# A change to a kernel

A Trainium2 kernel in Tile. Each change is traced through the code before it is run; then its result is given, and at the end why.

## The inputs

From the reference program:

~~~python
D_MODEL = 1024
BATCH = 1
SEQ = 1024
DEPTH = 1
DEC_BATCH = 8
DEC_SEQ = 8
PAST_LEN = 2048
PAGE_SIZE = 128
SB_HEADS = 8
SB_HEAD_DIM = 64
SB_WIDTH = SB_HEADS * SB_HEAD_DIM
Q_BLOCK = 128
SB_BIAS_HI = -6.0
SB_BIAS_LO = -11.0
RET_HEADS = 4
RET_QK_DIM = 128
RET_V_DIM = 256
RET_QK_WIDTH = RET_HEADS * RET_QK_DIM
RET_V_WIDTH = RET_HEADS * RET_V_DIM
RET_CHUNK = 128
ROPE_BASE = 10000.0
D_FF = 2816
NORM_EPS = 1e-6
POOL_NUM = 5
POOL_DEN = 4
IN_WIDTH = 3 * SB_WIDTH + 2 * RET_QK_WIDTH + 2 * RET_V_WIDTH + 2 * D_MODEL
kernel_name = 'stickbreak_retention_hybrid_step'
F32 = jnp.float32
_drawn_inputs = setup_inputs
def setup_inputs(seed: int = 0) -> dict:
    key = jax.random.key(seed)
    ks = jax.random.split(key, 32)
    n_pages = PAST_LEN // PAGE_SIZE
    n_used = DEC_BATCH * n_pages
    n_pool = (n_used * POOL_NUM) // POOL_DEN
    def w(k, shape, fan_in):
        return jax.random.normal(k, shape, F32) * (fan_in ** -0.5)
    def gain(k, dim):
        return 1.0 + 0.02 * jax.random.normal(k, (DEPTH, dim), F32)
    page_table = jax.random.permutation(ks[5], n_pool)[:n_used].reshape(DEC_BATCH, n_pages).astype(jnp.int32)
    sb_bias = (jnp.linspace(SB_BIAS_HI, SB_BIAS_LO, SB_HEADS, dtype=F32)[None, :]
               + 0.1 * jax.random.normal(ks[21], (DEPTH, SB_HEADS), F32))
    return {
        'x_prompt': jax.random.normal(ks[0], (BATCH, SEQ, D_MODEL), F32),
        'x_sample': jax.random.normal(ks[1], (DEC_BATCH, DEC_SEQ, D_MODEL), F32),
        'cache_k': jax.random.normal(ks[2], (DEPTH, n_pool, PAGE_SIZE, SB_HEADS, SB_HEAD_DIM), F32),
        'cache_v': jax.random.normal(ks[3], (DEPTH, n_pool, PAGE_SIZE, SB_HEADS, SB_HEAD_DIM), F32),
        'state_ret': jax.random.normal(ks[4], (DEPTH, DEC_BATCH, RET_HEADS, RET_QK_DIM, RET_V_DIM), F32),
        'page_table': page_table,
        'g_ffn1_pre': gain(ks[6], D_MODEL),
        'w_ffn1_gu': w(ks[7], (DEPTH, D_MODEL, 2 * D_FF), D_MODEL),
        'w_ffn1_down': w(ks[8], (DEPTH, D_FF, D_MODEL), D_FF),
        'g_ffn1_post': gain(ks[9], D_MODEL),
        'g_mix_pre': gain(ks[10], D_MODEL),
        'w_in': w(ks[11], (DEPTH, D_MODEL, IN_WIDTH), D_MODEL),
        'sb_bias': sb_bias,
        'ret_gn_g': gain(ks[12], RET_V_WIDTH),
        'w_sb_out': w(ks[13], (DEPTH, SB_WIDTH, D_MODEL), SB_WIDTH),
        'w_ret_out': w(ks[14], (DEPTH, RET_V_WIDTH, D_MODEL), RET_V_WIDTH),
        'w_o': w(ks[15], (DEPTH, D_MODEL, D_MODEL), D_MODEL),
        'g_mix_post': gain(ks[16], D_MODEL),
        'g_ffn2_pre': gain(ks[17], D_MODEL),
        'w_ffn2_gu': w(ks[18], (DEPTH, D_MODEL, 2 * D_FF), D_MODEL),
        'w_ffn2_down': w(ks[19], (DEPTH, D_FF, D_MODEL), D_FF),
        'g_ffn2_post': gain(ks[20], D_MODEL),
    }
def setup_inputs(seed=0):
    import zlib
    import numpy as np
    out = dict(_drawn_inputs(seed))
    spreads = {}
    factors = {'g_ffn1_post': 3.889,
     'ret_gn_g': 11.274,
     'g_mix_post': 11.009,
     'g_ffn2_pre': 19.286,
     'g_ffn2_post': 36.031,
     'cache_k': 4.668,
     'cache_v': 3.713,
     'sb_bias': 4.122,
     'w_sb_out': 3.578}
    for name, (base, spread) in spreads.items():
        noise = np.random.default_rng([zlib.crc32(name.encode()), seed]).standard_normal(out[name].shape)
        drawn = base * np.exp(spread * noise) if base else spread * noise
        out[name] = __import__('jax').numpy.asarray(drawn.astype(out[name].dtype))
    for name, factor in factors.items():
        out[name] = (out[name] * factor).astype(out[name].dtype)
    return out
~~~

## The kernel

This version passes the check below. Parts that the changes do not touch are left out, as marked.

~~~python
import math
from contextlib import ExitStack
from functools import partial
from itertools import chain
import concourse.bass as bass
import concourse.tile as tile
from concourse import mybir
from concourse._compat import with_exitstack
from concourse.masks import make_identity
F32 = mybir.dt.float32
F32R = mybir.dt.float32r
I32 = mybir.dt.int32
AF = mybir.ActivationFunctionType
ALU = mybir.AluOpType
PSUM = bass.MemoryType.PSUM
DRAM = bass.MemoryType.DRAM
P = 128
# ... lines 18 to 21 left out
TP = 1024
TD = 64
T = TP + TD
CH = [(0, 384), (384, 384), (768, 320)]
TOK = [(128 * i, min(128, T - 128 * i)) for i in range(9)]
NB = 8
# ... lines 28 to 30 left out
RH = 4
RC = 256
EPS = 1e-6
# ... lines 34 to 50 left out
class Trunk:
    def __init__(self, ctx, tc, io):
        self.ctx, self.tc, self.nc, self.io = ctx, tc, tc.nc, io
# ... lines 54 to 64 left out
    def t(self, pool, shape, tag, dtype=F32, bufs=None):
        kw = {} if bufs is None else {"bufs": bufs}
        return pool.tile(shape, dtype, tag=tag, name=self.nm(tag), **kw)
    def bank(self, tag):
        bufs = {"pa": 2, "pb": 2, "pc": 3, "pm": 1}[tag]
        return self.t(self.psum, [P, 512], tag, bufs=bufs)
    def hi(self, dst, src):
        return self.nc.scalar.activation(dst, src, AF.Copy)
    def lo(self, dst, src, hi, eng=None):
        (eng or self.nc.vector).tensor_tensor(dst, src, hi.bitcast(F32), op=ALU.subtract)
# ... lines 75 to 80 left out
        before = {}
# ... lines 82 to 93 left out
    def mm3(self, ps, wh, wl, xh, xl, first, last, more=False):
# ... lines 95 to 101 left out
    def unit(self, src, pool=None, sfx="", eng=None, raw=None):
# ... lines 103 to 125 left out
        nc, io = self.nc, self.io
# ... lines 127 to 131 left out
        self.ident = self.t(cp, [P, P], "ident")
        make_identity(nc, self.ident)
        self.ones = self.t(cp, [P, P], "ones")
# ... lines 135 to 169 left out
        io = self.io
# ... lines 171 to 182 left out
    def parts(self, u, b, src, k=slice(None), eng=None):
# ... lines 184 to 189 left out
        for b, src in zip((B11, B12, B21, B22), (q11, q12, q21, q22)):
# ... lines 191 to 256 left out
    def x_scale(self, pl, ss, at):
# ... lines 258 to 260 left out
        sv = ss.rearrange("p (j q) -> p j q", q=2)
# ... lines 262 to 283 left out
        at = [(0, P), (P, P)]
# ... lines 285 to 302 left out
        tiles = list(self.token_tiles(o0, T - o0))
# ... lines 304 to 335 left out
    def squares(self, pl, src, n, kn, ks=None, width=320):
        nc = self.nc
        for d in range(kn):
            if d == 0:
                a = self.t(pl, [P, width], "acc")
            sq = self.t(pl, [P, width], "sq", bufs=2 if width < 512 else 4) if d else a
            nc.scalar.activation(sq[:, :n], src[:, d, :n], AF.Square)
            if d:
                nc.vector.tensor_tensor(a[:, :n], a[:, :n], sq[:, :n], op=ALU.add)
        return a
# ... lines 346 to 348 left out
    def square_rows(self, pl, src, n, kn, out, width):
        nc = self.nc
        w, at = self.rows_at(n)
        for d in range(kn):
            sq = self.t(pl, [P, width], "sq", bufs=2)
# ... lines 354 to 376 left out
        w, at = self.rows_at(n)
# ... lines 378 to 384 left out
        w, at = self.rows_at(n)
        for j, o in enumerate(at):
            self.nc.tensor.matmul(out[:, o : o + w], self.ones[:w, :], dg[:w, j, :w], start=True, stop=True)
    def rstd(self, pl, a, n, kn, tag):
        out = self.bank(tag)
        with self.tc.high_priority():
            w, at = self.rows_at(n)
            self.row_sums(a, out, w, at, n)
            self.spread(self.diagonals(pl, n, kn, out), n, out)
        return out
# ... lines 395 to 472 left out
    def swiglu_hidden(self, w, u, n):
# ... lines 474 to 484 left out
        def parts(c, h):
# ... lines 486 to 509 left out
        nc.scalar.activation(p1, px[:, :n], AF.Copy)
        py = self.bank("pb")
        product(py, "S2", T2)
        tt(u2, py[:, :n], p1, op=ALU.add)
        pw = self.bank("pa")
        product(pw, "S3", T3)
        tt(p7, pw[:, :n], u2, op=ALU.add)
        pz = self.bank("pb")
        product(pz, "S1", T1)
        tt(p7, pz[:, :n], p7, op=ALU.add)
# ... lines 520 to 525 left out
        tt(c21, pw[:, :n], u2, op=ALU.add)
        tt(h1, h1, c21, op=ALU.mult)
        parts(slice(0, n), h1)
        product(pz, "S4", B22, False, True, True)
        tt(h2, pz[:, :n], u2, op=ALU.add)
        nc.scalar.activation(h2, h2, AF.Silu)
        tt(h2, h2, p7, op=ALU.mult)
        parts(slice(n, 2 * n), h2)
        yield hh, hl
    def right(self):
        yc = ExitStack()
        with self.tc.using_default_side("right"):
            y = [self.t(self.pool(f"y{p}", yc), [P, KD, 2 * n], f"y{p}") for p, (o, n) in enumerate(PASSES)]
# ... lines 539 to 550 left out
    def ffn(self, q, y, wgu, wdown, chunks, side, begin):
        nc = self.nc
        with self.fctx as ctx:
# ... lines 554 to 558 left out
            def down(p, g, dw, hid):
                o0 = PASSES[p][0]
                for o, n in chunks[p] if p or g + 2 < NF else ((0, 256), (256, 256)):
                    c = slice(o - o0, o - o0 + n)
                    for d in range(KD):
                        dd = slice(d * P, (d + 1) * P)
                        ps = self.bank("pc")
                        for j, ((wh, wl), (hh, hl)) in enumerate(zip(dw, hid)):
# ... lines 567 to 570 left out
                        else:
                            nc.vector.tensor_tensor(y[p][:, d, c], y[p][:, d, c], ps[:, :n], op=ALU.add)
            for p, (o, n) in enumerate(PASSES):
                before = None
                for g in range(0, NF, 2):
# ... lines 576 to 584 left out
                    for i, gen in enumerate(gens):
# ... lines 586 to 601 left out
                    sums = self.late_sums(q)
                before()
    def gates_out(self, specs, pool=None):
        nc, io = self.nc, self.io
        ws = [self.unit(self.cols(io["w_in"][0], cb * P), pool=pool if i > 3 else None, sfx="g" if i > 3 else "",
                        eng=nc.gpsimd if pool else None)
              for i, (cb, _, _) in enumerate(specs)]
        for c, (o, n) in enumerate(CH):
            for (wh, wl), (cb, row, silu) in zip(ws, specs):
                ps = self.bank("pa")
# ... lines 612 to 618 stand in the diff
                nc.sync.dma_start(row[:, o : o + n], g[:, :n])
                yield
    def gate_steps(self, specs, after=None):
        nc, io = self.nc, self.io
        ws = [self.unit(self.cols(io["w_in"][0], cb * P)) for cb, _, _ in specs]
        yield
        for c, (o, n) in enumerate(CH):
            for (wh, wl), (_, row, _) in zip(ws, specs):
                ps = self.bank("pa")
                for k in range(KD):
# ... lines 629 to 635 stand in the diff
            if after is not None:
                after(c)
    def fill(self, k=1, after=None):
        if after is None and len(self.marks) >= BEHIND:
            after = self.marks[-BEHIND]
        while self.tiles and len(self.live) < 2:
            gen = self.tiles.pop(0)
            next(gen)
            self.live.append(gen)
# ... lines 645 to 656 left out
    def ret_prep(self, c):
# ... lines 658 to 668 left out
        def parts():
            for k in range(KD):
                self.hi(h[:, k, :n], lf[:, k, :n])
                self.lo(l[:, k, :n], lf[:, k, :n], h[:, k, :n])
                yield
        self.prep.append(parts())
# ... lines 675 to 677 left out
    def ret_steps(self, d):
        nc, io = self.nc, self.io
        wh, wl = self.unit(self.cols(io["w_ret_out"][0], d * P), eng=nc.gpsimd)
        yield
        for c, (o, n) in enumerate(CH):
            while len(self.prep) > 2 - c:
                self.prep_step()
            ps = self.bank("pa")
            for k in range(KD):
# ... lines 687 to 693 stand in the diff
                yield
    def through(self, gen, k, other=None):
        due = 0.0
        for _ in gen:
            due += k
            self.prep_step()
            while due >= 1.0:
                due -= 1.0
                if other is None or next(other, self) is self:
                    self.fill(1)
    def prompt_sb(self):
        nc, io = self.nc, self.io
        win = io["w_in"][0]
        with ExitStack() as ctx:
# ... lines 708 to 716 left out
            nc.vector.tensor_scalar(biasn, bias, -1.0, None, op0=ALU.mult)
            lanes = (slice(0, 64), slice(64, 128))
            heads = {}
            def proj(p):
                qs = [self.t(qp, [P, TP], "qs", F32R, bufs=3) for e in range(2)]
                kh = [self.t(qp, [P, TP], "kh", F32R, bufs=3) for e in range(2)]
                kl = [self.t(qp, [P, TP], "kl", F32R, bufs=3) for e in range(2)]
# ... lines 724 to 726 left out
                def ev_q(c, o, n, ps):
                    m = min(n, TP - o)
                    for e in range(2):
                        self.hi(qs[e][lanes[e], o : o + m], ps[lanes[e], :m])
                        self.lo(qs[e][lanes[1 - e], o : o + m], ps[lanes[e], :m], qs[e][lanes[e], o : o + m])
                    if m < n:
                        nc.scalar.activation(self.qdec[:, p, :], ps[:, m:n], AF.Copy)
                def natural(src, c, o, n):
                    pt = self.bank("pc")
                    for j in range(3):
                        w = min(P, n - j * P)
                        nc.tensor.transpose(pt[:w, j * P : (j + 1) * P], src[:, j * P : j * P + w], self.ident)
                    return pt
                def out_rows(pt, c, o, n, rows_out, new):
                    st = self.t(sp, [P, 384], "nat", bufs=1)
                    w = 3 if c < 2 else 2
                    nc.scalar.activation(st[:, : w * P], pt[:, : w * P], AF.Copy)
                    dst = rows_out[0, 0].rearrange("(a q) h d -> q a (h d)", q=P)
                    nc.sync.dma_start(dst[:, o // P : o // P + w, p * P : (p + 1) * P],
                                        st[:, : w * P].rearrange("q (a x) -> q a x", x=P))
                    if c == 2:
                        nc.scalar.activation(new[:64, p * P : (p + 1) * P], pt[:64, 256:384], AF.Copy)
                    return st
                def ev_k(c, o, n, ps):
                    m = min(n, TP - o)
                    kf = self.t(sp, [P, 384], "kf", bufs=1)
                    nc.scalar.activation(kf[:, :n], ps[:, :n], AF.Copy)
                    for e in range(2):
                        a, b = lanes[e], lanes[1 - e]
                        self.hi(kh[e][a, o : o + m], ps[a, :m])
                        self.lo(kl[e][a, o : o + m], ps[a, :m], kh[e][a, o : o + m])
                        nc.gpsimd.dma_start(kh[e][b, o : o + m], kh[e][a, o : o + m])
                        nc.gpsimd.dma_start(kl[e][b, o : o + m], kl[e][a, o : o + m])
                    out_rows(natural(kf, c, o, n), c, o, n, io["k_rows_prompt"], self.knew)
                def ev_v(c, o, n, ps):
                    vf = self.t(sp, [P, 384], "kf", bufs=1)
                    nc.scalar.activation(vf[:, :n], ps[:, :n], AF.Copy)
                    pt = natural(vf, c, o, n)
                    w = 3 if c < 2 else 2
                    out_rows(pt, c, o, n, io["v_rows_prompt"], self.vnew)
                    pv = pt[:, : w * P].rearrange("q (a e d) -> q a e d", e=2, d=64)
                    a0 = o // P
                    for e in range(2):
                        self.hi(vs[e][:, a0 : a0 + w, 0:64], pv[:, :, e, :])
                        self.lo(vs[e][:, a0 : a0 + w, 64:128], pv[:, :, e, :], vs[e][:, a0 : a0 + w, 0:64])
# ... lines 772 to 774 left out
                for x, ev in enumerate((ev_q, ev_k, ev_v)):
                    nxt = self.unit(cols[x + 1]) if x < 2 else None
                    for c, (o, n) in enumerate(CH):
# ... lines 778 to 789 left out
            def head(h):
                qs, kh, kl, vs = heads.pop(h)
                for c in range(4):
                    ats = [None] * (c // 2 + 1)
                    def weights(bt, g, w, half, ats=ats):
                        if ats[g] is None:
                            ats[g] = [self.t(ap_, [P, 4, 256], "at", F32R, bufs=5) for x in range(2)]
                        tp = self.bank("pc")
                        for j in range(w):
                            nc.tensor.transpose(tp[:, j * P : (j + 1) * P], bt[:, j * P : (j + 1) * P], self.ident)
                        tv = tp[:, : w * P].rearrange("q (j x) -> q j x", x=P)
                        ah = ats[g][0][:, :w, half * P : (half + 1) * P]
                        self.hi(ah, tv)
                        self.lo(ats[g][1][:, :w, half * P : (half + 1) * P], tv, ah)
                    def values(c=c, ats=ats):
                        po = self.bank("pm")
                        last = 2 * c + 1
                        for j in range(last + 1):
                            lo = 0 if j < last else P
# ... lines 809 to 818 left out
                    for half in range(2):
# ... lines 820 to 822 left out
                        for g in range(i // 4, -1, -1):
# ... lines 824 to 831 left out
                            pt = self.t(bp, [P, 516], "pt", bufs=2)
# ... lines 833 to 864 left out
    def decode_sb(self):
        nc, io = self.nc, self.io
# ... lines 867 to 870 left out
        with ExitStack() as ctx:
# ... lines 872 to 897 left out
            qd = self.t(kp_, [P, 2, 576], "qd", F32R)
# ... lines 899 to 902 left out
            def logits(g, ats):
# ... lines 904 to 910 left out
                def stick(z, w, left, masked=None):
                    pt = self.t(dp, [P, 516], "pt", bufs=2)
# ... lines 913 to 961 left out
                def product(bt, ps, b2, j, m, kth, ktl):
# ... lines 963 to 966 left out
                    if m == 3:
                        tmp = self.t(dp, [64, 512], "ztmp", bufs=1)
                        nc.scalar.activation(tmp, ps[64:128, :], AF.Copy)
                        nc.vector.tensor_tensor(
                            bt[b2 * 64 : b2 * 64 + 64, :].rearrange("q (h x i) -> q h i x", h=2, i=2),
                            ps[0:64, :].rearrange("q (h i x) -> q h i x", h=2, i=2),
                            tmp.rearrange("q (h i x) -> q h i x", h=2, i=2), op=ALU.add)
# ... lines 974 to 979 left out
                for j in range(NG - 1, -1, -1):
                    bt = self.t(dp, [P, 512], "bt", bufs=2)
                    for b2 in range(2):
# ... lines 983 to 985 left out
                        for m in range(4):
                            tp = self.bank("pc")
                            for i in range(4):
                                nc.tensor.transpose(tp[:, i * P : (i + 1) * P],
                                                    kp[i // 2][:, (i % 2) * 512 + m * P : (i % 2) * 512 + (m + 1) * P],
                                                    self.ident)
                            kth = self.t(kp_, [P, 512], "kth", F32R, bufs=3)
                            ktl = self.t(kp_, [P, 512], "ktl", F32R, bufs=3)
                            self.hi(kth, tp)
                            self.lo(ktl, tp, kth)
# ... lines 996 to 1010 left out
            def values(g, ats):
# ... lines 1012 to 1016 left out
                for b2 in range(2):
                    po = self.bank("pm")
                    late = []
                    for j in range(NG, -1, -1):
                        for i in range(4 if j < NG else 1):
# ... lines 1022 to 1028 left out
                            self.hi(vh, src)
                            self.lo(vl, src, vh)
# ... lines 1031 to 1037 left out
                    nc.scalar.activation(tmp, po[64:128, :], AF.Copy)
                    nc.vector.tensor_tensor(od[b2 * 64 : b2 * 64 + 64, :], po[0:64, :], tmp, op=ALU.add)
                tp = self.bank("pc")
                for m in range(4):
                    nc.tensor.transpose(tp[:, m * P : (m + 1) * P], od[:, m * P : (m + 1) * P], self.ident)
                for e in range(2):
                    ln = slice(64 * e, 64 * e + 64)
                    for m in range(4):
                        src = tp[ln, m * P : (m + 1) * P].rearrange("q (b x) -> q b x", x=64)
                        src = src[:, :, (2 * m + e) * 8 : (2 * m + e) * 8 + 8]
                        dst = ost[ln, m, g * 16 : g * 16 + 16].rearrange("q (b t) -> q b t", t=8)
                        nc.vector.tensor_copy(dst, src)
# ... lines 1050 to 1072 left out
            nc.sync.dma_start(self.osT.rearrange("(m q) t -> q m t", q=P)[:, :, TP:T], ost)
    def retention(self):
        nc, io = self.nc, self.io
        win = io["w_in"][0]
        gam = [1.0 - 2.0 ** (-5 - h) for h in range(RH)]
        with ExitStack() as ctx:
            rp = self.pool("ret", ctx)
            cos = self.t(rp, [P, T], "cos")
            sin = self.t(rp, [P, T], "sin")
            nc.sync.dma_start(cos, io["c_cos"])
# ... lines 1083 to 1110 stand in the diff
                                                       self.gain["ret_gn_g"][:, gk : gk + 1], rs[:, :n],
                                                       op0=ALU.mult, op1=ALU.mult)
                    nc.vector.tensor_tensor(oc[:, :, :n], oc[:, :, :n], gs[:, :, :n], op=ALU.mult)
                    nc.sync.dma_start(self.orT[r * 256 : (r + 1) * 256, o : o + n].rearrange(
                        "(v q) t -> q v t", q=P), oc[:, :, :n])
                def ev_rope(full):
                    def ev(c, o, n, ps):
                        xs = self.t(rp, [P, 384], "rxs", bufs=2)
                        dst = full[:, o : o + n]
                        nc.scalar.activation(xs[0:64, :n], ps[64:128, :n], AF.Copy)
                        nc.scalar.activation(xs[64:128, :n], ps[0:64, :n], AF.Copy)
                        nc.vector.tensor_tensor(dst, ps[:, :n], cos[:, o : o + n], op=ALU.mult)
                        nc.vector.tensor_tensor(xs[:, :n], xs[:, :n], sin[:, o : o + n], op=ALU.mult)
                        nc.vector.tensor_tensor(dst, dst, xs[:, :n], op=ALU.add)
                    return ev
                def ev_v(vt):
                    def ev(c, o, n, ps):
                        m = min(n, TP - o)
                        vf = self.t(rp, [P, 384], "rxs", bufs=2)
                        nc.scalar.activation(vf[:, :n], ps[:, :n], AF.Copy)
                        pt = self.bank("pc")
                        for j in range(3):
                            w = min(P, n - j * P)
                            nc.tensor.transpose(pt[:w, j * P : (j + 1) * P], vf[:, j * P : j * P + w], self.ident)
                        a, w = o // P, m // P
                        pv = pt[:, : w * P].rearrange("q (a x) -> q a x", x=P)
                        dh = vh[:, a : a + w, vt * P : (vt + 1) * P]
# ... lines 1138 to 1144 stand in the diff
                for vt in range(2):
                    self.dense(self.unit(self.cols(win, 2560 + r * 256 + vt * P)), self.u, "pa", ev_v(vt))
                self.all(self.gates_out([self.g_gates[2 * r]]))
                self.all(self.gates_out([self.g_gates[2 * r + 1]]))
                def sample_states(b0):
                    s0 = self.t(rp, [P, 2, 256], "s0", bufs=2)
                    nc.sync.dma_start(s0, io["state_ret"][0, b0 : b0 + 2, r].rearrange("b d v -> d b v"))
                    pS = self.bank("pm")
                    for j in range(2):
# ... lines 1154 to 1163 stand in the diff
                pz = self.bank("pb")
                nc.tensor.matmul(pz[:64, :64], kf[:, TP:T], qf[:, TP:T], start=True, stop=True)
                sd = self.t(rp, [64, 64], "sd")
                nc.vector.tensor_tensor(sd, pz[:64, :64], ddec, op=ALU.mult)
                qm = self.t(rp, [P, 576], "qm")
                nc.gpsimd.memset(qm, 0.0)
# ... lines 1170 to 1181 stand in the diff
                    cs = slice(m * RC, (m + 1) * RC)
                    parts = []
                    for nm_, full in (("rqh", qf), ("rkh", kf)):
                        h = self.t(rp, [P, RC], nm_, F32R, bufs=2)
                        l = self.t(rp, [P, RC], nm_ + "l", F32R, bufs=2)
                        self.hi(h, full[:, cs])
                        self.lo(l, full[:, cs], h)
                        parts.append((h, l))
                    (qh, ql), (kh, kl) = parts
                    pt = self.bank("pc")
                    kdh = self.t(rp, [P, 2, P], "kdh", F32R, bufs=2)
                    kdl = self.t(rp, [P, 2, P], "kdl", F32R, bufs=2)
                    for s in range(2):
                        nc.tensor.transpose(pt[:, s * P : (s + 1) * P],
                                            kf[:, m * RC + s * P : m * RC + (s + 1) * P], self.ident)
                        dk = rk[:, r, s : s + 1]
                        nc.scalar.activation(kdh[:, s, :], pt[:, s * P : (s + 1) * P], AF.Copy, scale=dk)
                        nc.vector.scalar_tensor_tensor(kdl[:, s, :], pt[:, s * P : (s + 1) * P], dk,
                                                       kdh[:, s, :].bitcast(F32), op0=ALU.mult, op1=ALU.subtract)
                    pz = self.bank("pb")
# ... lines 1202 to 1215 stand in the diff
                        self.hi(qdh, qd)
                        self.lo(qdl, qd, qdh)
                    po = self.bank("pb")
                    for vt in range(2):
                        vc = slice(vt * P, (vt + 1) * P)
                        out = po[:, vt * RC : (vt + 1) * RC]
                        for s in range(2):
                            a = 2 * m + s
                            cc = slice(s * RC, (s + 1) * RC)
# ... lines 1225 to 1228 left out
                    finish(po.rearrange("q (v c) -> q v c", v=2), m * RC, RC)
                    pS = self.bank("pm")
                    for s in range(2):
                        a = 2 * m + s
                        self.mm3(pS[:, :256], kdh[:, s, :], kdl[:, s, :], vh[:, a, :], vl[:, a, :], s == 0, s == 1)
                    nst = self.t(rp, [P, 256], "rst", bufs=2)
                    if m == 0:
                        nc.vector.tensor_copy(nst, pS[:, :256])
                    else:
                        nc.vector.scalar_tensor_tensor(nst, st, gam[r] ** RC, pS[:, :256], op0=ALU.mult, op1=ALU.add)
                    st = nst
                    if m < last:
                        sh = self.t(rp, [P, 256], "rsh", F32R)
                        sl = self.t(rp, [P, 256], "rsl", F32R)
                        self.hi(sh, st)
                        self.lo(sl, st, sh)
                    else:
                        nc.sync.dma_start(io["ret_state_prompt"][0, 0, r], st)
                    sample_states(2 * m)
                on = self.t(rp, [64, 256], "odn")
                nc.scalar.activation(on, po_s[:64, :256], AF.Copy)
                pt = self.bank("pc")
                for vt in range(2):
                    self.last = nc.tensor.transpose(pt[:, vt * 64 : (vt + 1) * 64], on[:, vt * P : (vt + 1) * P],
                                                    self.ident[:64, :64]).ins
                finish(pt[:, :128].rearrange("q (v c) -> q v c", v=2), TP, TD)
    def mixer_in(self, ends, done):
        nc, io = self.nc, self.io
        with ExitStack() as ctx:
            self.gstage = self.pool("gst", ctx)
            self.g_gates = [(28 + d, self.grT[d * P : (d + 1) * P, :], True) for d in range(KD)]
# ... lines 1260 to 1280 left out
            with ExitStack() as ctx2:
# ... lines 1282 to 1284 left out
                self.qdec = self.t(kp, [P, 4, TD], "qdec")
# ... lines 1286 to 1291 left out
    def mixer_out(self):
        nc, io = self.nc, self.io
        mch = [(0, 512), (512, 288), (800, 288)]
        with ExitStack() as ctx:
# ... lines 1296 to 1299 left out
            mh, ml = ([self.t(m1 if c else m0, [P, KD, n], f"m{x}{c}", F32R) for c, (o, n) in enumerate(mch)]
                      for x in "hl")
            with ExitStack() as ctx2:
                op = self.pool("mo", ctx2)
                sh, sl = {}, {}
                for c, (o, n) in reversed(list(enumerate(mch))):
                    sh[c], sl[c] = (self.t(op, [P, 4, n], f"s{x}{c}", F32R) for x in "hl")
                for c, (o, n) in enumerate(mch):
                    for q in range(4):
                        raw = self.t(gp, [P, 512], "sq", bufs=4)
                        nc.sync.dma_start(raw[:, :n], self.osT[q * P : (q + 1) * P, o : o + n])
                        self.hi(sh[c][:, q, :n], raw[:, :n])
                        self.lo(sl[c][:, q, :n], raw[:, :n], sh[c][:, q, :n])
                w1 = [self.unit(io["w_sb_out"][0][:, j * 256 : (j + 1) * 256].rearrange("(k p) c -> p k c", p=P))
                      for j in range(4)]
                for c, (o, n) in enumerate(mch):
                    for d in range(KD):
                        wh, wl = w1[d // 2]
                        cc = slice((d % 2) * P, (d % 2 + 1) * P)
# ... lines 1319 to 1326 left out
                        nc.vector.tensor_tensor(g[:, :n], g[:, :n], ps[:, :n], op=ALU.mult)
                        nc.vector.tensor_tensor(m[:, :n], m[:, :n], g[:, :n], op=ALU.add)
                        self.hi(mh[c][:, d, :n], m[:, :n])
                        self.lo(ml[c][:, d, :n], m[:, :n], mh[c][:, d, :n])
# ... lines 1331 to 1334 left out
            def product(c, w, d):
# ... lines 1336 to 1341 left out
                nc.scalar.activation(y[p][:, d, o - PASSES[p][0] : o - PASSES[p][0] + n], ps[:, :n], AF.Copy)
# ... lines 1343 to 1346 left out
            self.all(self.boundary(gp, y[0], 0, 512, self.h1T, self.gain["g_mix_post"], self.gain["g_ffn2_pre"],
                                   self.h2T, lambda *x: None, ("pm", "pc"), width=512))
# ... lines 1349 to 1353 left out
    def run(self):
        nc, io = self.nc, self.io
# ... lines 1356 to 1358 left out
        def first_boundary(pool, p, o, n, emit, tags, fast=False):
            c = slice(o - PASSES[p][0], o - PASSES[p][0] + n)
# ... lines 1361 to 1425 left out
        def stages(p, o, n, tag):
# ... lines 1427 to 1429 left out
            for a in range(o, o + n, P):
# ... lines 1431 to 1433 left out
                for h in range(2):
                    ps = self.bank(tag)
                    for k in range(4):
                        nc.tensor.transpose(ps[:w, k * P : (k + 1) * P], v[:, 4 * h + k, :], self.ident)
                    nc.scalar.activation(st[:w, 4 * h : 4 * h + 4, :],
                                         ps[:w, :].rearrange("q (k c) -> q k c", c=P), AF.Copy)
                rows_out(a, w, st)
                yield
        def residual_rows(i):
            o, n = tail[i]
            for h in range(2):
                raw = ya[:, 3072 + 512 * h : 3584 + 512 * h].rearrange("p (k t) -> p k t", t=P)[:, :, :n]
                nc.sync.dma_start(raw, self.h2T[h * 512 : (h + 1) * 512, o : o + n].rearrange("(k p) t -> p k t", p=P))
                ps = self.bank("pc")
                for k in range(4):
                    nc.tensor.transpose(ps[:n, k * P : (k + 1) * P], raw[:, k, :], self.ident)
                nc.scalar.activation(h2n[i][:n, h * 512 : (h + 1) * 512], ps[:n, :], AF.Copy)
        def side2(p, i):
# ... lines 1452 to 1457 left out
            else:
                if i == 0:
                    todo["ends"] = chain.from_iterable([stages(0, o, 256, "pc") for o in (0, 256)])
# ... lines 1461 to 1470 left out
        def stages_last(pl, o, n):
            yv = y[1][:, :, o - PASSES[1][0] :]
            a = self.squares(pl, yv, n, KD)
            for d in range(KD):
                nc.scalar.activation(yv[:, d, :], yv[:, d, :], AF.Copy, scale=gain["g_ffn2_post"][:, d : d + 1])
            tp = {}
            for h in range(2):
                for i, (to, tn) in enumerate(tail):
                    tp[i, h] = self.bank((("pc", "pc", "pa"), ("pc", "pb", "pa"))[h][i])
                    for k in range(4):
                        nc.tensor.transpose(tp[i, h][:tn, k * P : (k + 1) * P],
                                            yv[:, 4 * h + k, to - o : to - o + tn], self.ident)
# ... lines 1483 to 1487 left out
            for h in range(2):
                for i, (to, tn) in enumerate(tail):
                    cols = slice(h * 512, (h + 1) * 512)
                    nc.vector.scalar_tensor_tensor(h2n[i][:tn, cols], tp[i, h][:tn, :], r[:tn, i : i + 1],
                                                   h2n[i][:tn, cols], op0=ALU.mult, op1=ALU.add)
# ... lines 1493 to 1505 left out
def _constants():
    import numpy as np
    f = np.float32
    half = 64
    freq = (10000.0 ** (-np.arange(half, dtype=np.float64) / half)).astype(f)
    pos = np.concatenate([np.arange(TP), np.tile(2048 + np.arange(8), NB)]).astype(f)
    ang = (freq[:, None] * pos[None, :]).astype(f)
    cos, sin = np.cos(ang.astype(np.float64)).astype(f), np.sin(ang.astype(np.float64)).astype(f)
    out = {"c_cos": np.concatenate([cos, cos]), "c_sin": np.concatenate([-sin, sin])}
    i = np.arange(P)
    out["c_causal"] = (i[None, :] < i[:, None]).astype(f)
    row, col = np.arange(P), np.arange(TD)
    rb, rt = row // 64, row % 8
    cb, ct = col // 8, col % 8
    out["c_decmask"] = np.stack(
        [((cb[None, :] == 2 * g + rb[:, None]) & (ct[None, :] < rt[:, None])) for g in range(4)], 1).astype(f)
    lg = np.log1p(-np.exp2(-5.0 - np.arange(RH)))
    sc = P ** -0.5
    s, c = np.arange(P), np.arange(RC)
    rdec = np.zeros((P, RH, 2, RC))
    rk = np.zeros((P, RH, 2))
    for st in range(2):
        df = c[None, :] - (st * P + s)[:, None]
        for h in range(RH):
            rdec[:, h, st] = np.where(df >= 0, np.exp(lg[h] * np.maximum(df, 0)), 0) * sc
            rk[:, h, st] = np.exp(lg[h] * (RC - 1 - st * P - s)) * sc
    out["c_rdec"] = rdec.reshape(P, RH, 2 * RC).astype(f)
# ... lines 1533 to 1545 stand in the diff
        "w_o", "g_mix_post", "g_ffn2_pre", "w_ffn2_gu", "w_ffn2_down", "g_ffn2_post"]
_OUTS = [("y_prompt", (1, 1024, 1024)), ("y_sample", (8, 8, 1024)),
         ("k_rows_prompt", (1, 1, 1024, 8, 64)), ("v_rows_prompt", (1, 1, 1024, 8, 64)),
         ("ret_state_prompt", (1, 1, 4, 128, 256)),
         ("k_rows_sample", (1, 8, 8, 8, 64)), ("v_rows_sample", (1, 8, 8, 8, 64)),
         ("ret_state_sample", (1, 8, 4, 128, 256))]
def kernel(**inputs):
    import numpy as _np
    import concourse.bacc as _bacc
    import concourse.tile as _tile
# ... lines 1556 to 1558 left out
    arrays, io = {}, {}
# ... lines 1560 to 1563 left out
        io[name] = nc.dram_tensor(f"in_{name}_dram", a.shape, _mybir.dt.from_np(a.dtype), kind="ExternalInput").ap()
    for name, shape in _OUTS:
        io[name] = nc.dram_tensor(f"out_{name}_dram", shape, F32, kind="ExternalOutput").ap()
# ... lines 1567 to 1570 left out
~~~

## The check

Each version is built for the chip and then run in the instruction-level simulator with its race detector on. The run must end, and the outputs must be finite and agree with the reference within bounds. A version can fail by a data race, a semaphore race, a deadlock, NaN or inf, wrong values, a read of memory that it has not written, or a refusal by the build. The simulator fills memory that was never written with NaN and refuses most reads of bytes that still belong to an earlier tile. Tile gives a tile its slot at its first write; tiles of one tag take their slots in the order in which the code first writes them, while other ready work may be reordered; a deadlock over slots is found when the kernel is built. The race detector takes semaphore waits and drains, with what follows from them, as order. Queue order serves between TensorE's matmuls and transposes, except in the row-tile case below; on another engine it does not order a compute instruction's write after an earlier compute instruction's read, whatever the distance. It also counts as data races, when nothing orders them, two engines on one PSUM bank and 32-partition quadrant, reads included; two matmuls from different row tiles of one tiling mode into one bank and quadrant; and two Pool instructions in which different Q7 cores both read or both write the same 16 partitions, the cores being counted from each operand's start partition. A wait on an engine's compute instruction covers its earlier compute instructions. Most reads of SBUF or PSUM bytes last written under another tensor's name are refused, padding included.

## Change 1, to the kernel above

~~~diff
--- before.py
+++ after.py
@@ -612,7 +612,7 @@
                 for k in range(KD):
                     self.mm3(ps[:, :n], wh[:, k, :], wl[:, k, :], self.u[0][c][:, k, :n], self.u[1][c][:, k, :n],
                              k == 0, k == KD - 1)
-                g = self.t(self.gstage, [P, 384], "gs", bufs=3)
+                g = self.t(self.gstage, [P, 384], "gs", bufs=2)
                 nc.scalar.activation(g[:, :n], ps[:, :n], AF.Sigmoid)
                 if silu:
                     nc.vector.tensor_tensor(g[:, :n], g[:, :n], ps[:, :n], op=ALU.mult)
@@ -629,7 +629,7 @@
                     self.mm3(ps[:, :n], wh[:, k, :], wl[:, k, :], self.u[0][c][:, k, :n], self.u[1][c][:, k, :n],
                              k == 0, k == KD - 1)
                     if k == KD - 1:
-                        g = self.t(self.gstage, [P, 384], "gs", bufs=3)
+                        g = self.t(self.gstage, [P, 384], "gs", bufs=2)
                         nc.scalar.activation(g[:, :n], ps[:, :n], AF.Sigmoid)
                         nc.sync.dma_start(row[:, o : o + n], g[:, :n])
                     yield
@@ -687,7 +687,7 @@
                 self.mm3(ps[:, :n], wh[:, k, :], wl[:, k, :], self.ro[0][c][:, k, :n], self.ro[1][c][:, k, :n],
                          k == 0, k == KD - 1)
                 if k == KD - 1:
-                    g = self.t(self.gstage, [P, 384], "gs", bufs=3)
+                    g = self.t(self.gstage, [P, 384], "gs", bufs=2)
                     nc.sync.dma_start(g[:, :n], self.gbT[d * P : (d + 1) * P, o : o + n])
                     nc.vector.tensor_tensor(g[:, :n], g[:, :n], ps[:, :n], op=ALU.mult)
                     nc.sync.dma_start(self.mrT[d * P : (d + 1) * P, o : o + n], g[:, :n])
@@ -1083,28 +1083,54 @@
             nc.sync.dma_start(sin, io["c_sin"])
             rk = self.t(rp, [P, RH, 2], "rk")
             nc.sync.dma_start(rk, io["c_rk"])
-            ddk = self.t(rp, [64, RH, NB], "ddk")
-            nc.sync.dma_start(ddk, io["c_ddk"])
             for r in range(RH):
                 rdec = self.t(rp, [P, 512], "rdec")
                 nc.sync.dma_start(rdec, io["c_rdec"][:, r, :])
                 ddec = self.t(rp, [64, 64], "ddec")
                 nc.sync.dma_start(ddec, io["c_ddec"][:, r, :])
-                rq = self.t(rp, [P, RC + TD], "rq")
+                rq = self.t(rp, [P, RC + 2 * TD], "rq")
                 nc.sync.dma_start(rq, io["c_rq"][r].partition_broadcast(P))
                 qf = self.t(rp, [P, T], "qf", bufs=2)
                 kf = self.t(rp, [P, T], "kf", bufs=2)
                 vh = self.t(rp, [P, 8, 256], "rvh", F32R)
                 vl = self.t(rp, [P, 8, 256], "rvl", F32R)
-                vdn = self.t(rp, [P, 256], "vdn")
-                nc.gpsimd.memset(vdn[64:128, :], 0.0)
+                vdn = self.t(rp, [64, 256], "vdn")
+                vxt = self.t(rp, [P, 2, 256], "vxt", F32R)
+                def under(src, parts, dst):
+                    x = self.t(rp, [P, 256], "ux", F32R)
+                    nc.gpsimd.memset(x.bitcast(F32), 0.0)
+                    xv = x.rearrange("p (b x) -> p b x", x=32)
+                    sv = src.rearrange("p (b t) -> p b t", t=8)
+                    for i, part in enumerate(parts):
+                        if part == "h":
+                            self.hi(xv[:, :, 8 * i : 8 * i + 8], sv)
+                        else:
+                            self.lo(xv[:, :, 8 * i : 8 * i + 8], sv, xv[:, :, 0:8])
+                    pt = self.bank("pc")
+                    for g in range(2):
+                        nc.tensor.transpose(pt[:, g * P : (g + 1) * P], x.bitcast(F32)[:, g * P : (g + 1) * P],
+                                            self.ident)
+                    self.hi(dst, pt[:, :256].rearrange("p (g x) -> p g x", x=P))
                 def finish(src, o, n):
                     oc = self.t(rp, [P, 2, RC], "oc", bufs=2)
                     nc.scalar.activation(oc[:, :, :n], src, AF.Copy)
                     gs = self.t(rp, [P, 2, RC], "rgs", bufs=1)
                     nc.sync.dma_start(gs[:, :, :n], self.grT[r * 256 : (r + 1) * 256, o : o + n].rearrange(
                         "(v q) t -> q v t", q=P))
-                    rs = self.rstd(rp, self.squares(rp, oc, n, 2, width=RC), n, 2, "pc")
+                    sq = self.t(rp, [P, 512], "rsc", bufs=2).rearrange("p (v c) -> p v c", v=2)[:, :, :n]
+                    nc.scalar.activation(sq, oc[:, :, :n], AF.Square)
+                    nc.vector.tensor_tensor(sq[:, 0], sq[:, 0], sq[:, 1], op=ALU.add)
+                    ah, al = (self.t(rp, [P, RC], x, F32R)[:, :n] for x in ("acch", "accl"))
+                    self.hi(ah, sq[:, 0])
+                    self.lo(al, sq[:, 0], ah)
+                    out = self.bank("pc")
+                    ones = self.ones.bitcast(F32R)
+                    nc.tensor.matmul(out[:, :n], ones, ah, start=True, stop=False)
+                    nc.tensor.matmul(out[:, :n], ones, al, start=False, stop=True)
+                    rs = sq[:, 1]
+                    nc.vector.tensor_scalar(rs, out[:, :n], 1.0 / (2 * P), EPS, op0=ALU.mult, op1=ALU.add)
+                    nc.vector.reciprocal(rs, rs)
+                    nc.scalar.activation(rs, rs, AF.Sqrt)
                     for vt in range(2):
                         gk = 2 * r + vt
                         nc.vector.scalar_tensor_tensor(oc[:, vt, :n], oc[:, vt, :n],
@@ -1138,7 +1164,8 @@
                         self.hi(dh, pv)
                         self.lo(vl[:, a : a + w, vt * P : (vt + 1) * P], pv, dh)
                         if m < n:
-                            nc.scalar.activation(vdn[:64, vt * P : (vt + 1) * P], pt[:64, 256:384], AF.Copy)
+                            nc.scalar.activation(vdn[:, vt * P : (vt + 1) * P], pt[:64, 256:384], AF.Copy)
+                            under(vf[:, m:n], "hhl", vxt[:, :, vt * P : (vt + 1) * P])
                     return ev
                 self.dense(self.unit(self.cols(win, 1536 + r * P)), self.u, "pa", ev_rope(qf))
                 self.dense(self.unit(self.cols(win, 2048 + r * P)), self.u, "pa", ev_rope(kf))
@@ -1154,10 +1181,9 @@
                         b = b0 + j
                         nc.tensor.matmul(po_s[:64, :256], qm[:, b * 64 : (b + 1) * 64], s0[:, j, :],
                                          start=False, stop=b == NB - 1)
-                        km = self.t(rp, [P, P], "km", bufs=2)
-                        nc.gpsimd.memset(km[64:128, :], 0.0)
-                        nc.vector.tensor_scalar(km[:64, :], kts, ddk[:, r, b : b + 1], None, op0=ALU.mult)
-                        nc.tensor.matmul(pS[:, j * 256 : (j + 1) * 256], km, vdn, start=True, stop=True)
+                        x = slice(32 * (b % 4), 32 * (b % 4) + 32)
+                        nc.tensor.matmul(pS[:, j * 256 : (j + 1) * 256], kxt[x, b // 4, :], vxt[x, b // 4, :],
+                                         start=True, stop=True)
                     s0f = s0.rearrange("q b v -> q (b v)")
                     nc.vector.scalar_tensor_tensor(s0f, s0f, gam[r] ** 8, pS, op0=ALU.mult, op1=ALU.add)
                     nc.sync.dma_start(io["ret_state_sample"][0, b0 : b0 + 2, r].rearrange("b d v -> d b v"), s0)
@@ -1170,12 +1196,12 @@
                 nc.vector.tensor_tensor(qm.rearrange("q (b x) -> q b x", x=72)[:, :, 0:8],
                                         qf[:, TP:T].rearrange("q (b t) -> q b t", t=8),
                                         rq[:, RC : RC + TD].rearrange("q (b t) -> q b t", t=8), op=ALU.mult)
-                pt = self.bank("pc")
-                nc.tensor.transpose(pt[:64, :P], kf[:, TP:T], self.ident)
-                kts = self.t(rp, [64, 256], "odn")[:, :P]
-                nc.scalar.activation(kts, pt[:64, :P], AF.Copy)
+                ks = self.t(rp, [P, TD], "ks")
+                nc.vector.tensor_tensor(ks, kf[:, TP:T], rq[:, RC + TD :], op=ALU.mult)
+                kxt = self.t(rp, [P, 2, P], "kxt", F32R)
+                under(ks, "hlh", kxt)
                 po_s = self.bank("pc")
-                nc.tensor.matmul(po_s[:64, :256], sd, vdn[:64, :], start=True, stop=False)
+                nc.tensor.matmul(po_s[:64, :256], sd, vdn, start=True, stop=False)
                 st = sh = sl = None
                 last = TP // RC - 1
                 for m in range(TP // RC):
@@ -1202,14 +1228,14 @@
                     for s in range(2):
                         ks = slice(s * P, (s + 1) * P)
                         self.mm3(pz[:, s * RC : (s + 1) * RC], kh[:, ks], kl[:, ks], qh, ql, True, True)
-                    sc = self.t(rp, [P, 512], "rsc")
+                    sc = self.t(rp, [P, 512], "rsc", bufs=2)
                     nc.vector.tensor_tensor(sc, pz, rdec, op=ALU.mult)
                     sch = self.t(rp, [P, 512], "rsch", F32R)
                     scl = self.t(rp, [P, 512], "rscl", F32R)
                     self.hi(sch, sc)
                     self.lo(scl, sc, sch)
                     if m:
-                        qd = self.t(rp, [P, RC], "rqd")
+                        qd = self.t(rp, [P, 512], "rsc", bufs=2)[:, :RC]
                         nc.vector.tensor_tensor(qd, qf[:, cs], rq[:, :RC], op=ALU.mult)
                         qdh = self.t(rp, [P, RC], "rqdh", F32R)
                         qdl = self.t(rp, [P, RC], "rqdl", F32R)
@@ -1533,13 +1559,12 @@
     out["c_rk"] = rk.astype(f)
     t = np.arange(TD) % 8
     b = np.arange(TD) // 8
-    out["c_rq"] = np.concatenate([np.exp(lg[:, None] * (c + 1.0)), np.exp(lg[:, None] * (t + 1.0))], 1).astype(f)
+    out["c_rq"] = np.concatenate([np.exp(lg[:, None] * (c + 1.0)), np.exp(lg[:, None] * (t + 1.0)),
+                                  np.exp(lg[:, None] * (7.0 - t)) * sc], 1).astype(f)
     df = t[None, :] - t[:, None]
     ok = (df >= 0) & (b[None, :] == b[:, None])
     out["c_ddec"] = (np.where(ok[:, None, :], np.exp(lg[None, :, None] * np.maximum(df, 0)[:, None, :]), 0)
                      * sc).astype(f)
-    out["c_ddk"] = (np.exp(lg[None, :, None] * (7.0 - t)[:, None, None])
-                    * (b[:, None] == np.arange(NB)[None, :])[:, None, :] * sc).astype(f)
     return {k: np.ascontiguousarray(v) for k, v in out.items()}
 _INS = ["x_prompt", "x_sample", "cache_k", "cache_v", "state_ret", "page_table", "g_ffn1_pre", "w_ffn1_gu",
         "w_ffn1_down", "g_ffn1_post", "g_mix_pre", "w_in", "sb_bias", "ret_gn_g", "w_sb_out", "w_ret_out",
~~~

### Trace

1. The hunks, in order.
- Lines 612, 629, 687: tag `gs` in `self.gstage` goes from 3 slots to 2.
- Line 1083: `ddk` is removed. `rq` widens to 256 + 128 = 384 columns. `vdn` shrinks to [64, 256] and loses its memset. New are `vxt` [128, 2, 256] F32R and `under` (tag `ux`, one `pc` bank per call). `finish` replaces `rstd` with `sq` (tag `rsc`, 2 slots), `acch`, `accl`, one `pc` bank and two matmuls on `self.ones.bitcast(F32R)`.
- Line 1138: `ev_v` writes all of `vdn` and calls `under(vf[:, m:n], "hhl", ...)`.
- Line 1154: `km` is removed. The `pS` matmul takes 32-partition slices of `kxt` and `vxt`.
- Line 1170: `kts` is removed. New are `ks` [128, 64] and `kxt` [128, 2, 128].
- Line 1202: `sc` and `qd` share tag `rsc`, 2 slots.
- Line 1533: `c_rq` gains 64 columns and `c_ddk` goes.

2. Tag `gs`. At all three sites the tile is written, used and stored by `nc.sync.dma_start` before the next `yield`. No tile waits on a later `gs` tile for its release, so two slots form no cycle.

3. Constants. `c_rq` is 256 + 64 + 64 = 384 wide, equal to `RC + 2 * TD`. `rq[:, RC + TD :]` is columns 320 to 383, holding exp(lg·(7−t))·sc with t = token % 8. This is the factor of the old `c_ddk` without its batch mask. The mask is now done by the slice `x`.

4. `under`. `src` is [128, 64]: in `ev_v` only c = 2 has `m < n`, with o = 768, n = 320, m = 256, so `vf[:, 256:320]`. `xv` is [128, 8, 32] and `sv` is [128, 8, 8]. Parts land at offsets 0, 8 and 16 of each 32-column block. Offsets 24 to 31 keep the zeros of the memset, which covers all 256 columns.
- "hhl": h, h, then lo against `xv[:, :, 0:8]`, which holds h.
- "hlh": h, lo against offset 0, h.
- The two fp32 transposes fill `pt[:, 0:256]` on all 128 partitions. Partition q of group g is column 128g + q of `x`, so batch b = 4g + q // 32.
- `kxt[x, b // 4, :]` with x = 32·(b % 4) onward therefore holds batch b. The contraction over 32 rows gives kh·vh + kl·vh + kh·vl + 0, the intended split product.
- `vxt` columns 0:128 and 128:256 are written at vt = 0 and vt = 1, both before `sample_states`. `vdn` is written the same way, and its only reader is now the `po_s` matmul with K = 64.

5. The name `ks`. The tile is written by the multiply and consumed by `under(ks, "hlh", kxt)` at trace time. The m loop later rebinds `ks` to a slice. For r = 1 the tile is created afresh before its use, so the rebinding reaches no reader.

6. Tag `rsc`, write order per m: `sc`, `qd` (m > 0), `sq`.
- m = 0: `sc` takes a slot and is freed after `self.hi(sch, sc)` and `self.lo(scl, sc, sch)`. `sq` takes the other.
- m = 1: `sc` reuses the first slot. `qd` needs `sq` of m = 0 or `sc` of m = 1 released; the former happens after the `scalar_tensor_tensor` reads of `rs`. Those depend only on m = 0 work. `sq` of m = 1 needs `sc` of m = 1 released, which needs `sch` and `scl` free from the `po` matmuls of m = 0.
- m = 3 and the closing `finish(…, TP, TD)` repeat this pattern.
Every wait points backwards in program order, so no slot cycle arises here.

7. Tag `pc`, 3 slots. `po_s` holds one from before the m loop until `on` is copied. Inside the loop `pt` and `out` use the other two, one after another. In `ev_v` the outer `pt` is live while `under` takes a second bank, and `po_s` of this head does not exist yet. In the last `finish`, `pt` has been read before `out` is written, and `po_s` has been read. The peak is three.

8. Values in `finish`. `sq` is [128, 2, n], and the two halves are summed into `sq[:, 0]`. The ones-matmul sums over partitions into every output partition, first with `start=True` and then accumulating. The scale 1/(2·128) = 1/256 matches 256 value channels. Reciprocal followed by Sqrt gives the inverse root. `rs = sq[:, 1]` overwrites a half whose only reader, the add, comes earlier. With n = 64 only written columns are read.

9. Operand legality. Does the builder accept `self.ones.bitcast(F32R)`, and `x` memset through an F32 view? The fill of `ones` stands in lines 135 to 169, which are left out. The Trainium skill does not say whether a matmul may read such a tile as float32r. This point stays open and carries no weight in the ranking. The slices of `kxt` and `vxt` start at 0, 32, 64 and 96, the same for both operands, which are the tile positions that the Trainium skill, "TensorE: Matmul & The Clock Gate", allows.

10. The new `pS` matmuls. `pS = self.bank("pm")` is one [128, 512] fp32 tile, 2048 bytes per partition, exactly one bank. The calls are `sample_states(2 * m)`:
- m = 0: b = 0 uses rows 0:32 and writes columns 0:256. b = 1 uses rows 32:64 and writes columns 256:512.
- m = 1: b = 2 uses rows 64:96, b = 3 uses rows 96:128.
- m = 3: b = 6 uses rows 64:96, b = 7 uses rows 96:128, group 1.
The stationary operand is [32, 128], so each output covers all 128 partitions, all four quadrants. The two matmuls of a call have the same shape, K = 32 and M = 128, so one tiling mode, and different row tiles. The removed pair used `km` and `vdn` with K = 128, a single row tile, for which queue order sufficed.

11. Does anything order the second after the first? Neighbours on TensorE per call: `po_s` (j = 0), `pS` (j = 0), `po_s` (j = 1), `pS` (j = 1).
- The removed `km` multiply on VectorE stood between them and is gone.
- The j = 1 matmul reads `kxt` and `vxt`, both finished before the m loop. It writes columns that j = 0 does not touch.
- The `po_s` matmul between them reads `qm` and `s0`, written by instructions that do not follow the j = 0 matmul.
- The only reader of `pS`, the `scalar_tensor_tensor` on `s0f`, comes after the j loop.
No wait that follows from the first matmul's completion precedes the second. Only queue order remains, and the check excludes it across row tiles. The Trainium skill, "PSUM — Partial Sum Buffer", states that different row tiles may not access one bank at once, that software must synchronize them, and that such a pair in one bank and quadrant raises the collision error. Disjoint columns do not help. An intervening instruction on the same queue is not a wait. The pair b = 0, b = 1 at r = 0, m = 0 is an unordered access to the `pm` bank.

12. Weighing. Slots (steps 2, 6, 7), indices (3, 4) and arithmetic (8) close on printed lines. A refusal over the float32r views of step 9 would come first, at build, but it is only possible and rests on unseen lines. The conflict of step 11 follows from printed lines and holds on every schedule, in all 16 calls of `sample_states`. The forecast is a build that succeeds and a race report on the `pm` bank at the first `sample_states(0)`.

Verdict before the run: it fails with a data race (chance of passing: 8 in 100).

### Result

The version failed with a data race.

~~~text
PsumBankConflict: PSUM bank conflict (core 0): PE WRITE(pm_1953_10999) and the earlier PE WRITE(pm_1953_10999) both use PSUM bank 7, partitions 0-31, and nothing orders them: the earlier instruction is PE instruction #6279 and engine PE is only synchronized with PE instructions through #6271. PSUM collision: two Tensor Engine matmuls from different row tiles (stationary operands at SBUF partitions 0 and 32, tiling mode 32x128) write the same PSUM bank quadrant (partitions 0-127 and 0-127) without ordering. The PE array runs different row tiles of one tiling mode concurrently; on trn2 this is NRT error 1004 (PSUM_COLLISION) at 4 or more fp32 columns per matmul and silently wrong sums at 1-2 columns.
Prior Instruction I-11001 :  PE Matmult wait:S[DVE_49]>=1338 out=[dt.float32@pm_1953_10999_set:[[512, 128], [1, 256]]] in=[dt.float32r@vxt_1857_10284_set:[[512, 32], [1, 256]], dt.float32r@kxt_1926_10908_set:[[256, 32], [1, 128]]] start_tensor_calc=True stop_tensor_calc=True tile_size=(32, 128) tile_position=(0, 0) 
Current Instruction I-11003 :  PE Matmult out=[dt.float32@pm_1953_10999_set+256:[[512, 128], [1, 256]]] in=[dt.float32r@vxt_1857_10284_set+16384:[[512, 32], [1, 256]], dt.float32r@kxt_1926_10908_set+8192:[[256, 32], [1, 128]]] start_tensor_calc=True stop_tensor_calc=True tile_size=(32, 128) tile_position=(32, 0)  update:S[PE_49]+=5
~~~

## Trying a fix

Steps 10 and 11 found it: I-11001 and I-11003 are the two `pS` matmuls at row tiles 0 and 32, both in `pm` bank 7. A repair must give one call a single row tile; batches b and b + 4 share one, without another bank.

~~~diff
--- before.py
+++ after.py
@@ -1176,8 +1176,8 @@
                 def sample_states(b0):
                     s0 = self.t(rp, [P, 2, 256], "s0", bufs=2)
-                    nc.sync.dma_start(s0, io["state_ret"][0, b0 : b0 + 2, r].rearrange("b d v -> d b v"))
+                    nc.sync.dma_start(s0, io["state_ret"][0, :, r].rearrange("(j b) d v -> d b j v", j=2)[:, b0, :, :])
                     pS = self.bank("pm")
                     for j in range(2):
-                        b = b0 + j
+                        b = b0 + 4 * j
                         nc.tensor.matmul(po_s[:64, :256], qm[:, b * 64 : (b + 1) * 64], s0[:, j, :],
                                          start=False, stop=b == NB - 1)
@@ -1187,5 +1187,5 @@
                     s0f = s0.rearrange("q b v -> q (b v)")
                     nc.vector.scalar_tensor_tensor(s0f, s0f, gam[r] ** 8, pS, op0=ALU.mult, op1=ALU.add)
-                    nc.sync.dma_start(io["ret_state_sample"][0, b0 : b0 + 2, r].rearrange("b d v -> d b v"), s0)
+                    nc.sync.dma_start(io["ret_state_sample"][0, :, r].rearrange("(j b) d v -> d b j v", j=2)[:, b0, :, :], s0)
                 pz = self.bank("pb")
                 nc.tensor.matmul(pz[:64, :64], kf[:, TP:T], qf[:, TP:T], start=True, stop=True)
@@ -1271,5 +1271,5 @@
                     else:
                         nc.sync.dma_start(io["ret_state_prompt"][0, 0, r], st)
-                    sample_states(2 * m)
+                    sample_states(m)
                 on = self.t(rp, [64, 256], "odn")
                 nc.scalar.activation(on, po_s[:64, :256], AF.Copy)
~~~

Calls 0 to 3 pair batches (0, 4), (1, 5), (2, 6) and (3, 7), so `x` is equal within a call and queue order suffices. The release of `pm` through VectorE separates calls. Batch 7 remains last, so `stop` holds. Loads and stores use the same new pairing, with no extra slot. The risk is a refused access pattern or a later fault hidden until now; neither shows in the printed lines. Chance of passing: 85 in 100.

The patched version passed the check.

The run confirms the pairing: the accesses were accepted, no hidden fault followed, and the state outputs agreed with the reference. The patched version was not run on a chip. The patch cures the fault by removing the second row tile from each call; it adds no wait and no bank. A single row tile per call is not the only repair, though the text before the patch says that a repair must give one: a wait between the two matmuls would also order them. The three hunks depend on one another, so none is proven alone.

## Why change 1 failed

The rule is the one that step 11 takes from the PSUM page: different row tiles may not access one PSUM bank at the same time, and ordering them is left to software. Disjoint columns do not lift it. Before the change `km` and `vdn` were contracted over 128 partitions, so the pair had a single row tile, for which queue order served.

That page records status 1004 from 4 fp32 columns upward, and these matmuls write 256 each, so a chip is likely harmed (not run).

The trace in hindsight. Steps 10 and 11 decided it, and they hold: the offsets in the message confirm the pair that they named. The message does not print the head; r = 0 is likely. The count of 16 calls (4 heads × 4 trips) holds, though the message reports one.

The doubt of step 9 is settled for the builder: the float32r views were built, and the patched version keeps them. No slot deadlock arose at build (steps 2, 6, 7). Step 8 assumed the fill of `self.ones`, which is left out; the passing outputs bear the assumption out. Step 12 was therefore wrong to say that the arithmetic closes on printed lines.

To carry over. When a change turns a 128-row contraction into slices of 32 or 64 partitions of the operands, list the start partition and the PSUM bank of each matmul by hand. Two of one tiling mode with different start partitions writing one bank and quadrant need a wait or an explicit drain between them, separate banks, or a new pairing that gives both the same start partition, even on disjoint columns.
